# A change to a kernel

A Trainium2 kernel in raw Bass. Each change is traced through the code before it is run; then its result is given, and at the end why.

## The inputs

From the reference program:

~~~python
D_MODEL = 1024
BATCH = 1
SEQ = 2048
DEPTH = 1
D_MIX = D_MODEL
D_LRU = D_MIX // 2
D_HY = D_MIX - D_LRU
LRU_HEADS = 8
LRU_HEAD_DIM = D_LRU // LRU_HEADS
LRU_CONV = 4
LRU_C = 8.0
HY_ORDER = 2
HY_CONV = 3
HY_BANDS = 16
HY_EMB = 2 * HY_BANDS + 1
HY_FFN = 64
HY_FAST_DECAY_PCT = 0.3
HY_SLOW_DECAY_PCT = 1.5
HY_DECAY_TARGET = 1e-2
D_IN = 2 * D_LRU + (HY_ORDER + 1) * D_HY
N_GROUPS = 4
EXPERTS_PER_GROUP = 8
N_EXPERTS = N_GROUPS * EXPERTS_PER_GROUP
TOP_K = 2
D_EXPERT = D_MODEL // 2
MOE_BLOCK = 128
EPS = 1e-6
kernel_name = "hybrid_lru_hyena_hmoe_encoder"
~~~

The reference program's inputs, by name, type and shape:

~~~text
x: float32 [1, 2048, 1024]
norm_mix_g: float32 [1, 1024]
w_in: float32 [1, 1024, 2560]
lru_conv_w: float32 [1, 4, 512]
lru_conv_b: float32 [1, 512]
lru_wr_f: float32 [1, 8, 64, 64]
lru_br_f: float32 [1, 512]
lru_wi_f: float32 [1, 8, 64, 64]
lru_bi_f: float32 [1, 512]
lru_lambda_f: float32 [1, 512]
lru_wr_b: float32 [1, 8, 64, 64]
lru_br_b: float32 [1, 512]
lru_wi_b: float32 [1, 8, 64, 64]
lru_bi_b: float32 [1, 512]
lru_lambda_b: float32 [1, 512]
hy_conv_w: float32 [1, 3, 1536]
hy_conv_b: float32 [1, 1536]
hy_filt_w1: float32 [1, 33, 64]
hy_filt_b1: float32 [1, 64]
hy_filt_freq1: float32 [1, 64]
hy_filt_w2: float32 [1, 64, 64]
hy_filt_b2: float32 [1, 64]
hy_filt_freq2: float32 [1, 64]
hy_filt_w3: float32 [1, 64, 2048]
hy_skip: float32 [1, 2, 512]
grp_norm_lru_g: float32 [1, 512]
grp_norm_hy_g: float32 [1, 512]
w_out: float32 [1, 1024, 1024]
norm_ffn_g: float32 [1, 1024]
router_group_w: float32 [1, 1024, 4]
router_group_b: float32 [1, 4]
router_expert_w: float32 [1, 1024, 32]
router_expert_b: float32 [1, 32]
exp_w1: float32 [1, 32, 1024, 512]
exp_w3: float32 [1, 32, 1024, 512]
exp_w2: float32 [1, 32, 512, 1024]
norm_final_g: float32 [1024]
~~~

## The kernel

This version passes the check below. Parts that the changes do not touch are left out, as marked.

~~~python
import math
from contextlib import ExitStack
import numpy as np
import concourse.bass as bass
from concourse import mybir
from concourse.bass import ds
P = 128
SEQ, D = 2048, 1024
CH = 512
KC = D // P
CT = CH // P
NCHUNK = SEQ // 512
EPS = 1e-6
N = 2 * SEQ
R = 64
N1, N2 = P, N // P
HALF = N1 // 2
PAIRS = N2 // 2
NT = 16
N_GROUPS, PER_GROUP = 4, 8
N_EXP = N_GROUPS * PER_GROUP
D_EXP = 512
N_BLOCKS = SEQ * 2 // P + N_EXP
LEAD = 2
N_SLOTS = (LEAD + N_BLOCKS) * P
IDX_COLS = LEAD + N_BLOCKS + 2
F32, F16, I32 = mybir.dt.float32, mybir.dt.float16, mybir.dt.int32
# ... lines 28 to 31 left out
    def __init__(self, eng, sem, base=0):
        self.eng, self.sem, self.base, self.n = eng, sem, base, 0
# ... lines 34 to 37 left out
BASE = 16
# ... lines 39 to 55 left out
def in_place(nc, ctx, name, shape):
    offset = -(-nc.sbuf_base // 32) * 32
    low = ctx.enter_context(nc.sbuf_tensor(f"{name}_lo", shape, F32R))
    return low, nc.alloc_sbuf_tensor_at(f"{name}_raw", shape, F32, offset=offset)
def norm_and_filters(nc, dram, h_hi, h_lo, X, invn, ident, kst_out, marks):
    GROUPS = 4
# ... lines 62 to 65 left out
    with ExitStack() as ctx:
        sb = lambda name, shape, dt=F32: ctx.enter_context(nc.sbuf_tensor(name, shape, dt))
        sem = PhaseSemaphores(nc, ctx)
        feats_in, vec_in, w2_in, gain_in, ident_in, f_in = (sem(n, 0) for n in ("feats_in", "vec_in", "w2_in", "gain_in", "ident_in", "f_in"))
        x_in, dec_in = [sem(f"x_in{g}", 0) for g in range(GROUPS)], [sem(f"dec_in{s}", 0) for s in range(4)]
# ... lines 71 to 84 left out
        gain = sb("gain", [P, D])
# ... lines 86 to 97 left out
        pair = lambda name: ctx.enter_context(nc.psum_tensor(name, [P, 2, CH], F32))
        pk, pa = [pair("fk0"), pair("fk1")], [pair("fp0"), pair("fp1")]
        flat = [pk[n // 2][:, n % 2, :] for n in range(4)]
        junk = pa[1].rearrange("p a n -> p (a n)")
        per = NT // GROUPS
        FIRST = 6
        order = [*range(1, N2), 0]
# ... lines 105 to 157 left out
        def _(pe):
# ... lines 159 to 177 left out
            def generate(j):
                if j >= 2:
                    pe.wait_ge(k_ready, j - 1)
                for o in range(2):
                    for h in range(2):
                        rows, out = slice(R * h, R * h + R), slice(R * (h ^ o), R * (h ^ o) + R)
# ... lines 184 to 216 left out
        def _(act):
            for g in range(GROUPS):
                act.dma_start(X[:, g * per:(g + 1) * per, :], x_t[:, g * per:(g + 1) * per, :]).then_inc(x_in[g], 16)
            def square(first, last):
                for i in range(first, last):
                    if i % per == 0:
                        act.wait_ge(x_in[i // per], 16)
                    if i:
                        act.wait_ge(squares, i)
                    act.activation(junk, X[:, i, :], ACT.Square, accum_out=ssq[:, i:i + 1]).then_inc(squares, 1)
            def root(n):
# ... lines 228 to 330 left out
Q_CONV_W, Q_CONV_B, Q_BR, Q_BI, Q_LAM = 0, 4, (5, 7), (6, 8), (9, 10)
Q_HW, Q_HB, Q_GA, N_Q = 11, 20, 23, 25
Q_EXP = (25, 26)
def project_and_lru(nc, dram, h_hi, h_lo, invn, ident, ps, kst_out, marks):
    with ExitStack() as ctx:
        sb = lambda name, shape, dt=F32: ctx.enter_context(nc.sbuf_tensor(name, shape, dt))
        sem = PhaseSemaphores(nc, ctx)
# ... lines 338 to 341 left out
        exp_ready, tanh_ready, sqrt_ready, scanned, y_ready, y_out = (
# ... lines 343 to 358 left out
        I, Q = [spread_out.rearrange("p b l g n -> p (b l g n)"), hc[:, 1, :]], tst.rearrange("p t n -> p (t n)")
# ... lines 360 to 378 left out
        after = lambda f, n=3: 4 * f + n + 1
# ... lines 380 to 387 left out
        marks.update(weighed=weighed, xraw=xraw, WG=WG, fs=fs, mm_done=mm_done, evac=evac, tr_evac=tr_evac, xc_ready=xc_ready, sa_out=sa_out,
                     gates_done=after(gate_place[CT - 1] + 3), projected=after(place["g", CT - 1]),
                     last_chunk=lambda n: after(place["g", CT - 1], n))
        block = yield
        @block.sync
        def _(sp):
# ... lines 394 to 401 left out
            def store_y(c):
                sp.wait_ge(y_ready, c + 1)
                sp.dma_start(dram["YT"][:, :, c, :].rearrange("t p n -> p t n"), Q.rearrange("p (t n) -> p t n", n=P)).then_inc(y_out, 16)
            rows = [("lru_conv_w", Q_CONV_W), ("lru_conv_b", Q_CONV_B), ("lru_br_f", 5), ("lru_bi_f", 6),
# ... lines 406 to 449 left out
        def _(pe):
            def project(j):
                f, s = place[TILES[j]], j % 2
                pe.wait_ge(w_low, j + 1)
                for n in range(NCHUNK):
                    at_least(pe, evac, after(f - 1, n))
                    out = pj[n].rearrange("p (t q) -> p t q", q=P)
                    for k in range(KC):
                        cols = slice(k * P, k * P + P)
                        hi, lo = h_hi[:, 4 * n:4 * n + 4, cols], h_lo[:, 4 * n:4 * n + 4, cols]
# ... lines 460 to 475 left out
            def gate_quarters(c):
                pe.wait_ge(xc_ready, c + 1)
                pe.wait_ge(wg_in, 16 * 8 * (c + 1))
                for kind in range(2):
                    for n in range(NCHUNK):
# ... lines 481 to 483 left out
                        for d in range(2):
                            for h in range(2):
                                rows, out = halves[h], halves[h ^ d]
# ... lines 487 to 631 left out
        def _(dve):
# ... lines 633 to 676 left out
            def gate_result(c):
                by_row = lambda a: a.rearrange("p (n q) -> p n q", n=HALF)
                for n in range(NCHUNK):
                    rows = slice(n * HALF // NCHUNK, (n + 1) * HALF // NCHUNK)
# ... lines 681 to 743 left out
def conv(nc, dram, h_at, ps, kst_out, marks):
    with ExitStack() as ctx:
        sb = lambda name, shape, dt=F32: ctx.enter_context(nc.sbuf_tensor(name, shape, dt))
        sem = PhaseSemaphores(nc, ctx)
# ... lines 748 to 758 left out
        at = lambda name, shape, offset, dt=F32: nc.alloc_sbuf_tensor_at(name, shape, dt, offset=offset)
# ... lines 760 to 858 left out
        def _(pe):
# ... lines 860 to 883 left out
            def inverse(n):
# ... lines 885 to 936 left out
        def _(act):
# ... lines 938 to 948 left out
            def high(k):
                if k % 2 == 0:
                    act.wait_ge(wo_in[k // 2], 16)
                act.activation(w_hi[:, k, :], w_raw[:, k, :], ACT.Copy, scale=gAB[:, k // 4, k % 4:k % 4 + 1]).then_inc(w_high, 1)
# ... lines 953 to 962 left out
            for l in range(NT):
# ... lines 964 to 967 left out
                act.activation(spread_out[:, c % 3, l % 2 * 2, :], (pz, *pk)[l % 3][:, 0, :], ACT.Copy).then_inc(a_act, 1)
# ... lines 969 to 982 left out
        def _(dve):
# ... lines 984 to 1000 left out
            def low(k):
                dve.wait_ge(w_high, k + 1)
                dve.scalar_tensor_tensor(out=w_lo[:, k, :], in0=w_raw[:, k, :], scalar=gAB[:, k // 4, k % 4:k % 4 + 1], in1=w_hi[:, k, :].bitcast(F32),
                                         op0=ALU.mult, op1=ALU.subtract).then_inc(w_low, 1)
# ... lines 1005 to 1038 left out
    B, Inv = np.zeros((HALF, 2, N2, 2, N2)), np.zeros((HALF, 2, N2, 2, N2))
    for j in range(1, HALF):
        th = 2 * np.pi * m * j / N1
        F[:, 2 * j], F[:, 2 * j + 1] = np.cos(th), -np.sin(th)
        IA[2 * j], IA[2 * j + 1] = 2 * np.cos(th[:HALF]), -2 * np.sin(th[:HALF])
        th = 2 * np.pi * np.outer(n2, j + N1 * n(N2)) / N
# ... lines 1045 to 1050 left out
        th = 2 * np.pi * n2 * k / N
# ... lines 1052 to 1072 left out
def output_projection(nc, dram, ident, marks):
    NL = N_GROUPS + N_EXP
    with ExitStack() as ctx:
        sb = lambda name, shape, dt=F32: ctx.enter_context(nc.sbuf_tensor(name, shape, dt))
        sem = PhaseSemaphores(nc, ctx)
        stage_in, gate_in = [sem(f"stage5_in{s}", 0) for s in range(3)], [sem(f"gate5_in{s}", 0) for s in range(2)]
        y_in, x_in = [sem(f"y_in{s}", 0) for s in range(4)], [sem(f"x5_in{s}", 0) for s in range(2)]
# ... lines 1080 to 1089 left out
        LG, tables, next_phase = yield sem
# ... lines 1091 to 1093 left out
        X2 = sb("X2", [P, 4, D])
        rw, both = sb("rw", [P, KC, R]), sb("both", [P, NL])
        rb = sb("rb", [P, NL])
        gain = sb("gain_ffn", [P, D])
# ... lines 1098 to 1104 left out
        junk = sb("junk5", [P, D])
        st = sb("st5", [P, 2, 12])
        bank = lambda name: ctx.enter_context(nc.psum_tensor(name, [P, 512], F32))
# ... lines 1108 to 1115 left out
        def at_least(eng, s, count):
            if count > 0:
                eng.wait_ge(s, count)
        @block.sync
        def _(sp):
# ... lines 1121 to 1130 left out
            def load_x(t):
                at_least(sp, x2_ready, 2 * t - 2)
                for g in range(2):
                    sp.dma_start(xt[HALF * g:HALF * g + HALF, t % 2, :], x_t[t, g]).then_inc(x_in[t % 2], 16)
# ... lines 1135 to 1165 left out
            sp.wait_ge(table_in, 16 * len(tables))
        @block.gpsimd
        def _(pool):
            def order_quarters(t):
                pool.wait_ge(h_ready, t + 1)
                at_least(pool, h_out, 16 * t)
                pool.tensor_copy(h_quarters[:, :, :, :], h[:, t % 2, :].rearrange("p (q a k) -> p q k a", q=4, k=KC)).then_inc(quartered, 1)
# ... lines 1173 to 1185 left out
        def _(pe):
            def collect(t):
                pe.wait_ge(stage_in[t // 2 % 3], 16 * (t // 6) + 16)
                at_least(pe, zb_split, t)
                for g in range(2):
                    rows = slice(g * HALF, g * HALF + HALF)
# ... lines 1192 to 1212 left out
            def logits(n, tiles=slice(0, 2)):
# ... lines 1214 to 1217 left out
                for k in range(KC):
                    rows = slice(k % 2 * R, k % 2 * R + R)
# ... lines 1220 to 1266 left out
        def _(act):
            def first_half(t):
# ... lines 1269 to 1271 left out
                act.activation(sq[:, s, :], yt[:, t % 4, :], ACT.Square).then_inc(sq_ready, 1)
                at_least(act, projB, 2 * t - 2)
                act.activation(y_hi[:, s, 0, :], yt[:, t % 4, :], ACT.Copy).then_inc(ya_round, 1)
            def second_half(t):
# ... lines 1276 to 1280 left out
                act.activation(junk[:, 0:CH], z[:, s, :], ACT.Square, accum_out=st[:, s, 8:9]).then_inc(z_squared, 1)
                act.wait_ge(z_turned, t + 1)
                act.activation(y_hi[:, s, 1, :], pz[:, :], ACT.Copy).then_inc(zb_round, 1)
            def turned(t):
                for b in range(2):
                    act.wait_ge(tr, 2 * t + b + 1)
                    at_least(act, lg_mm, t // 2)
                    act.activation(hT[:, 4 * b:4 * b + 4, t % 2, :], by_k(pt[b]), ACT.Copy).then_inc(hT_ready, 1)
                act.wait_ge(quartered, t + 1)
                act.dma_start(dram["H2"][t * P:t * P + P, :], h_quarters.rearrange("p q k a -> p (q k a)")).then_inc(h_out, 16)
            def copy_logits(n):
                act.wait_ge(lg_mm, n + 1 + n // (NT // 2 - 1))
                at_least(act, folded, n)
                act.activation(lgS[:, :], lgT, ACT.Copy).then_inc(lg_copied, 1)
            first_half(0)
            second_half(0)
            for t in range(NT):
                s, q = t % 2, t % 4
                act.wait_ge(ms_inv, t + 1)
                act.activation(st[:, s, 4:6], st[:, s, 2:4], ACT.Sqrt).then_inc(rms_ready, 1)
# ... lines 1301 to 1308 left out
                act.dma_start(dram["X2"][t], X2[:, q, :]).then_inc(x2_out[q], 16)
                at_least(act, s2_ready, t)
                act.wait_ge(z_squared, min(t + 2, NT))
                act.activation(junk[:, :], X2[:, q, :], ACT.Square, accum_out=st[:, s, 9:10]).then_inc(s2_ready, 1)
                act.wait_ge(ms2_inv, t + 1)
                act.activation(st[:, s, 7:8], st[:, s, 6:7], ACT.Sqrt).then_inc(rs2, 1)
# ... lines 1315 to 1320 left out
        def _(dve):
            def add_bias(n):
                dve.wait_ge(folded, n + 1)
                dve.tensor_tensor(LG[:, 2 * n:2 * n + 2, :], pl, rb[:, :].unsqueeze(1).broadcast_to([P, 2, NL]), ALU.add).then_inc(lg_ready, 1)
# ... lines 1325 to 1331 left out
            def split_a(t):
# ... lines 1333 to 1335 left out
                dve.tensor_tensor(y_lo[:, s, 0, :], yt[:, t % 4, :], y_hi[:, s, 0, :].bitcast(F32), ALU.subtract).then_inc(ya_split, 1)
            def split_b(t):
                s = t % 2
                dve.wait_ge(zb_round, t + 1)
                dve.tensor_tensor(y_lo[:, s, 1, :], pz[:, :], y_hi[:, s, 1, :].bitcast(F32), ALU.subtract).then_inc(zb_split, 1)
# ... lines 1341 to 1343 left out
            for t in range(NT):
# ... lines 1345 to 1349 left out
                dve.tensor_scalar(st[:, s, 0:1], psq[:, 0:1], 1.0 / CH, EPS, ALU.mult, ALU.add).then_inc(ms, 1)
                dve.wait_ge(ms, t + 1)
                dve.reciprocal(st[:, s, 2:4], st[:, s, 0:2]).then_inc(ms_inv, 1)
# ... lines 1353 to 1355 left out
                dve.wait_ge(x_in[s], 32 * (t // 2) + 32)
# ... lines 1357 to 1377 left out
                dve.tensor_scalar(st[:, s, 10:11], st[:, s, 9:10], 1.0 / D, EPS, ALU.mult, ALU.add).then_inc(ms2, 1)
                dve.wait_ge(ms2, t + 1)
                dve.reciprocal(st[:, s, 6:7], st[:, s, 10:11]).then_inc(ms2_inv, 1)
# ... lines 1381 to 1385 left out
                dve.scalar_tensor_tensor(out=h[:, s, :], in0=X2[:, q, :], scalar=st[:, s, 7:8],
                                         in1=gain[:, :], op0=ALU.mult, op1=ALU.mult).then_inc(h_ready, 1)
            add_bias(NT // 2 - 1)
        yield
def route(nc, marks):
    NL = N_GROUPS + N_EXP
    FAR = 99.0
    with ExitStack() as ctx:
        sem = PhaseSemaphores(nc, ctx)
        steps, e_ready, exp_done, M_ready, counted = (sem(n) for n in ("r_steps", "e_ready", "exp_done", "M_ready", "counted"))
        place_ready, idx_mm, hit = sem("place_ready"), sem("idx_mm"), sem("hit")
        row_ready, col_ready, weight_mm = sem("row_ready"), sem("col_ready"), sem("weight_mm")
# ... lines 1398 to 1404 stand in the diff
            cursor[where] = offset + math.prod(shape[1:]) * (2 if dt == F16 else 4)
            return nc.alloc_sbuf_tensor_at(name, shape, dt, offset=offset)
        tri, ones, pos8, thr, tok, line, again, pad, quarter = (tables[n] for n in ("tri", "ones", "pos8", "thr", "tok", "line", "again", "pad", "quarter"))
        hit16, row16, col16 = (put("wy", n, [P, 2, NT, width], F16) for n, width in (("hit16", IDX_COLS), ("row16", P), ("col16", IDX_COLS)))
        row, col = put("wy", "row", [P, 2, NT, P], F32R), put("wy", "col", [P, 2, NT, 2, IDX_COLS], F32R)
        gates, g_hi, g_lo, slots = put("wy", "gates", [P, 2, NT]), put("wy", "g_hi", [P, 2, NT], F32R), put("wy", "g_lo", [P, 2, NT], F32R), put("wy", "slots", [P, 2, NT], I32)
        sb = lambda name, shape, dt=F32: put("xg", name, shape, dt)
        blank, token, pick = sb("blank", [P, IDX_COLS]), sb("token", [P, IDX_COLS], F16), sb("pick", [P, 4, 4, P // 4], F16)
# ... lines 1413 to 1418 left out
        M = [sb(f"M{i}", [P, NT, N_GROUPS, PER_GROUP]) for i in range(2)]
        Ms, tri16, ones16 = sb("Ms", [P, N_EXP, NT], F16), sb("tri16", [P, P], F16), sb("ones16", [P, P], F16)
        base, total = sb("base", [P, N_EXP * NT]), sb("total", [P, N_EXP])
        over = sb("over", [P, N_EXP, NT - 1])
        nb, cum = sb("nb", [P, N_EXP]), sb("cum", [P, N_EXP])
# ... lines 1424 to 1429 stand in the diff
        block = yield
        @block.gpsimd
        def _(pool):
            by_quarter = ident[:, :].rearrange("p (j b) -> p j b", j=4)
# ... lines 1434 to 1462 left out
        def _(act):
            act.activation(tri16[:, :], tri[:, :], ACT.Copy).then_inc(tables_ready, 1)
            act.activation(ones16[:, :], ones[:, :], ACT.Copy).then_inc(tables_ready, 1)
# ... lines 1466 to 1469 left out
            for c in range(2):
                act.wait_ge(hit, BASE + 2 * c + 2)
                act.activation(row[:, c, :, :], row16[:, c, :, :], ACT.Copy).then_inc(row_ready, 1)
        @block.vector
        def _(dve):
# ... lines 1475 to 1487 left out
            dve.tensor_tensor(e4[:, :, :], lg, over_last(m4[:, :], 4), ALU.subtract).then_inc(e_ready, 1)
# ... lines 1489 to 1493 left out
            dve.tensor_tensor(ex[:, :], m2[:, :], m1[:, :], ALU.subtract).then_inc(e_ready, 1)
# ... lines 1495 to 1529 left out
            for c in range(2):
                dve.tensor_tensor(hit16[:, c, :, :], across(line[:, 0:IDX_COLS], IDX_COLS), over_last(place[:, 0, c, :], IDX_COLS), ALU.is_equal).then_inc(hit, 1)
                dve.tensor_tensor(row16[:, c, :, :], across(line[:, :], P), over_last(place[:, 1, c, :], P), ALU.is_equal).then_inc(hit, 1)
                dve.wait_ge(hit, BASE + 2 * c + 2)
                dve.tensor_tensor(col16[:, c, :, :], hit16[:, c, :, :], over_last(tok[:, :], IDX_COLS), ALU.mult).then_inc(place_ready, 1)
            step(dve.tensor_copy(g_hi[:, :, :], gates[:, :, :]))
            step(dve.tensor_tensor(g_lo[:, :, :], gates[:, :, :], g_hi[:, :, :].bitcast(F32), ALU.subtract))
            def weigh(c, parts=(0, 1)):
                for part in parts:
                    g = (g_hi, g_lo)[part]
                    dve.tensor_tensor(col[:, c, :, part, :], hit16[:, c, :, :], over_last(g[:, c, :].bitcast(F32), IDX_COLS), ALU.mult).then_inc(col_ready, 1)
            weigh(0, (0,))
            dve.wait_ge(idx_mm, BASE + 1)
            dve.tensor_scalar(token[:, :], pr[:, 0:IDX_COLS], 1.0, 1.0, ALU.max, ALU.subtract).then_inc(token_ready, 1)
            step(dve.tensor_scalar(blank[:, :], pr[:, 0:IDX_COLS], 0.0, pad[:, 0:1], ALU.is_equal, ALU.mult))
            dve.scalar_tensor_tensor(out=spot[:, :], in0=pr[:, 0:IDX_COLS], scalar=-1.0, in1=blank[:, :], op0=ALU.add, op1=ALU.add).then_inc(idx_set, 1)
            dve.wait_ge(picked, BASE + 1)
# ... lines 1547 to 1552 stand in the diff
                dve.tensor_tensor(weight[:, :], weight[:, :], pw[:, IDX_COLS:2 * IDX_COLS], ALU.add).then_inc(weight_set, 1)
            marks["set_weight"] = set_weight
        yield
def experts(nc, dram, ident, marks):
    with ExitStack() as ctx:
        sb = lambda name, shape, dt=F32: ctx.enter_context(nc.sbuf_tensor(name, shape, dt))
        sem = PhaseSemaphores(nc, ctx)
        FT = D_EXP // P
        SLABS = KC + FT
# ... lines 1562 to 1576 stand in the diff
        marks["wh_at"] = -(-nc.sbuf_base // 32) * 32
        wh = [sb("wh_hi", [P, KC, D], F32R), sb("wh_lo", [P, KC, D], F32R)]
        marks["wy_at"] = nc.sbuf_base
# ... lines 1580 to 1591 stand in the diff
        py = [bank("pyy0"), bank("pyy1")]
        marks["banks"] = p1, p3, bank("pidx"), bank("pweights"), bank("pquarter")
        marks["ident"] = ident
        x_turned = xT.rearrange("p (j k b) -> p k j b", j=4, k=KC)
        by_part = lambda w, j: w[:, j:j + 2, :].rearrange("p t (c f) -> p c t f", c=2)
        by_j = lambda x: x.rearrange("p k (j b) -> p k j b", j=4)
        def per_block(eng, name, body, following=None, on=lambda e, r: None):
            B = eng.alloc_register(f"block_{name}")
            eng.reg_mov(B, 0)
            def blocks_of(e, r):
                n = eng.value_load(nblk[0:1, 0, ds(e, 1)], min_val=1, max_val=NT)
                with eng.Fori(0, n):
                    body(e, eng.snap(B))
                    on(e, r)
                    eng.reg_add(B, B, 1)
            with eng.Fori(0, N_EXP // 2 - (1 if following else 0)) as e2:
                for r in range(2):
                    blocks_of(e2 * 2 + r, r)
                    if following:
                        following(e2 * 2 + r + 1, eng.snap(B), 1 - r)
            if following:
                blocks_of(N_EXP - 2, 0)
                following(N_EXP - 1, eng.snap(B), 1)
                blocks_of(N_EXP - 1, 1)
            return eng.snap(B)
        def clear_results(dve):
            dve.memset(py[0][:, :], 0.0)
            dve.memset(py[1][:, :], 0.0).then_inc(y_done, 1)
        marks["clear_results"] = clear_results
        block = yield
        @block.sync
        def _(sp):
            with sp.Fori(0, N_EXP) as e:
                for pair in range(PAIRS):
                    if pair < D_PAIRS:
                        sp.wait_ge(lowered, BASE + (e - 1) * D_PAIRS + pair + 1)
                    else:
                        sp.wait_ge(lowered_last, BASE + e)
                    j = 2 * pair
                    if pair < H_PAIRS:
                        for c, name in enumerate(("exp_w1", "exp_w3")):
                            src = dram[name].rearrange("o e (p k) f -> p (o e) k f", p=P)[:, ds(e, 1), j:j + 2]
                            sp.dma_start(slabs[:, pair, c], src.rearrange("p a k f -> p (a k) f")).then_inc(raw_in[pair], 16)
                    else:
                        for k in (j - KC, j - KC + 1):
                            src = dram["exp_w2"].rearrange("o e (k p) f -> p (o e) k f", p=P)[:, ds(e, 1), k]
                            sp.dma_start(raw[:, KC + k, :], src.rearrange("p a f -> p (a f)")).then_inc(raw_in[pair], 16)
        @block.gpsimd
        def _(pool):
            def gather_first():
                for j in range(4):
                    pool.indirect_dma_start(out=xg[:, j, :], out_offset=None, in_=quarter_rows,
                                            in_offset=bass.IndirectOffsetOnAxis(ap=idx[:, j, LEAD:LEAD + 1], axis=0)).then_inc(xg_in, 16)
            def gather(B):
                pool.tensor_copy(cur[:, :], idx[:, :, ds(B + LEAD, 1)].rearrange("p j a -> p (j a)")).then_inc(idx_ready, 1)
                pool.wait_ge(idx_ready, BASE + B)
                pool.sem_inc(pool_passed, 1)
                for j in range(4):
                    pool.indirect_dma_start(out=xg[:, j, :], out_offset=None, in_=quarter_rows,
                                            in_offset=bass.IndirectOffsetOnAxis(ap=cur[:, j:j + 1], axis=0)).then_inc(xg_in, 16)
            def gather_after(B):
                pool.wait_ge(trx, BASE + B + 1)
                pool.wait_ge(xg_in, B * 64 + 64)
                gather(B + 1)
            def scatter(B):
                pool.wait_ge(y_evac, BASE + B + 1)
                pool.tensor_copy(cur_spot[:, :], spot[:, ds(B, 1)]).then_inc(spot_ready, 1)
                pool.wait_ge(spot_ready, BASE + B + 1)
                pool.sem_inc(pool_passed, 1)
                pool.indirect_dma_start(out=rows, out_offset=bass.IndirectOffsetOnAxis(ap=cur_spot[:, :], axis=0),
                                        in_=yb[:, :], in_offset=None, compute_op=ALU.add).then_inc(y_out, 16)
            def split_last(e, B, r):
                pool.wait_ge(rounded, BASE + e * PAIRS + PAIRS)
                hi, lo = (v[:, r * FT + 2:r * FT + 4, :] for v in wy)
                pool.tensor_tensor(lo, raw[:, SLABS - 2:SLABS, :], hi.bitcast(F32), ALU.subtract).then_inc(lowered_last, 1)
            def added(B):
                pool.wait_ge(y_out, B * 16 + 16)
                pool.sem_inc(y_added, 1)
            rows = dram["X2"].rearrange("t p d -> (t p) d")
            quarter_rows = dram["H2"].rearrange("t (q d) -> (t q) d", q=4)
            pool.wait_ge(marks["idx_set"], BASE + 2)
            gather_first()
            gather_after(0)
            split_last(0, 0, 0)
            def body(e, B):
                scatter(B)
# ... lines 1678 to 1689 stand in the diff
            pe.reg_mov(e1, 0)
            pe.reg_mov(place1, 0)
            def products(acc, hi, lo, k, whi, wlo, n):
                for i, (x, w) in enumerate(((hi, whi), (hi, wlo), (lo, whi))):
                    mm = pe.matmul(acc[:, :], x[:, k, :], w, start=(k == 0 and i == 0), stop=(k == n - 1 and i == 2))
# ... lines 1695 to 1699 left out
            def y(B):
                e, place = pe.snap(e1), pe.snap(place1)
                pe.wait_ge(alo_ready, BASE + B + 1)
                pe.wait_ge(y_evac, BASE + B + 1)
                for k in range(FT):
                    if k == 0:
                        pe.wait_ge(lowered, BASE + e * D_PAIRS + D_PAIRS)
                    elif k == 2:
                        pe.wait_ge(lowered_last, BASE + e + 1)
# ... lines 1709 to 1714 left out
            def body(e, B):
                pe.wait_ge(a_ready, BASE + B + 1)
                for k in range(KC):
                    if k % 4 == 0:
                        pe.wait_ge(xlo_ready, BASE + B * 2 + k // 4 + 1)
                    if k % 2 == 0:
                        pe.wait_ge(lowered, BASE + e * D_PAIRS + k // 2 + 1)
                    for acc, cols in ((p1, slice(0, D_EXP)), (p3, slice(D_EXP, 2 * D_EXP))):
                        mm = products(acc, x_hi, x_lo, k, wh[0][:, k, cols], wh[1][:, k, cols], KC)
                    mm.then_inc(used, 1)
# ... lines 1725 to 1732 left out
        def _(act):
            def split_x(B):
                act.wait_ge(trx, BASE + B + 1)
                for h in range(2):
                    some = slice(4 * h, 4 * h + 4)
                    act.activation(by_j(x_hi[:, some, :]), x_turned[:, some], ACT.Copy).then_inc(xhi_ready, 1)
# ... lines 1739 to 1749 stand in the diff
                    j = 2 * pair
                    act.wait_ge(raw_in[pair], BASE + (e + 1) * 32)
                    if pair < H_PAIRS:
                        act.wait_ge(used, BASE + B * KC + j + 2 - KC)
                        act.activation(by_part(wh[0], j), slabs[:, pair], ACT.Copy).then_inc(rounded, 1)
                    else:
                        act.wait_ge(y_done, BASE + B + 1)
                        act.activation(wy[0][:, r * FT + j - KC:r * FT + j - KC + 2, :], raw[:, j:j + 2, :], ACT.Copy).then_inc(rounded, 1)
            split_w(0, 0, 0, range(H_PAIRS))
# ... lines 1759 to 1765 stand in the diff
            def body(e, B):
                split_a(B)
                store_y(B)
                act.wait_ge(used, BASE + B * KC + KC)
                act.wait_ge(a_ready, BASE + B + 1)
                act.activation(s1[:, :], p1[:, :], ACT.Silu).then_inc(s_ready, 1)
# ... lines 1772 to 1780 stand in the diff
                for h in range(2):
                    some = slice(4 * h, 4 * h + 4)
                    dve.wait_ge(xhi_ready, BASE + B * 2 + h + 1)
                    dve.tensor_tensor(by_j(x_lo[:, some, :]), x_turned[:, some], by_j(x_hi[:, some, :]).bitcast(F32), ALU.subtract).then_inc(xlo_ready, 1)
            def turn(B):
                dve.wait_ge(xg_in, B * 64 + 64)
                dve.wait_ge(xhi_ready, BASE + B * 2)
                dve.wait_ge(xlo_ready, BASE + B * 2)
                dve.transpose(xT[:, :], xg.rearrange("p j d -> p (j d)")).then_inc(trx, 1)
                dve.wait_ge(trx, BASE + B + 1)
            def split_a(B):
                dve.wait_ge(ahi_ready, BASE + B + 1)
                dve.tensor_tensor(a_lo[:, :, :], pta.rearrange("p (k n) -> p k n", k=FT), a_hi[:, :, :].bitcast(F32), ALU.subtract).then_inc(alo_ready, 1)
            def split_w(e, B, r, some=range(D_PAIRS)):
                for pair in some:
                    j = 2 * pair
                    dve.wait_ge(rounded, BASE + e * PAIRS + pair + 1)
                    if pair < H_PAIRS:
                        dve.tensor_tensor(by_part(wh[1], j), slabs[:, pair], by_part(wh[0], j).bitcast(F32), ALU.subtract).then_inc(lowered, 1)
                    else:
                        hi, lo = (v[:, r * FT + j - KC:r * FT + j - KC + 2, :] for v in wy)
                        dve.tensor_tensor(lo, raw[:, j:j + 2, :], hi.bitcast(F32), ALU.subtract).then_inc(lowered, 1)
            dve.memset(a[:, :], 0.0).then_inc(a_ready, 1)
            split_w(0, 0, 0, range(2))
            turn(0)
            split_x(0)
            split_w(0, 0, 0, range(2, H_PAIRS))
            marks["set_weight"]()
            split_w(0, 0, 0, range(H_PAIRS, D_PAIRS))
            def body(e, B):
# ... lines 1811 to 1815 left out
                split_x(B + 1)
            split_a(per_block(dve, "dve", body, split_w))
        yield
def final_norm(nc, dram, marks):
    with ExitStack() as ctx:
# ... lines 1821 to 1836 stand in the diff
                    sp.dma_start(gain[:, :], dram["norm_final_g"].partition_broadcast(P)).then_inc(gain_in, 16)
            for t in range(NT):
                sp.wait_ge(o_ready, t + 1)
                for g in range(2):
                    sp.dma_start(out_t[t, g], x[HALF * g:HALF * g + HALF, t, :]).then_inc(o_out, 16)
            sp.wait_ge(o_out, 32 * NT)
# ... lines 1843 to 1858 stand in the diff
                dve.wait_ge(squared, t + 1)
                dve.tensor_scalar(st[:, t, 1:2], st[:, t, 0:1], 1.0 / D, EPS, ALU.mult, ALU.add).then_inc(mean, 1)
# ... lines 1861 to 1874 stand in the diff
    return dict(tri=np.triu(np.ones((P, P), np.float32), 1), ones=np.ones((P, P), np.float32),
                pos8=np.broadcast_to(np.arange(8, dtype=np.float32) - 99, (P, 8)).copy(),
                thr=np.broadcast_to(P * np.arange(1, NT, dtype=np.float32), (P, NT - 1)).copy(),
                tok=(tau[None] * P + p[:, None] + 1).astype(np.float32), pad=(SEQ + 1 + p[:, None]).astype(np.float32), quarter=(p[:, None] // 32).astype(np.float32), line=np.broadcast_to(np.arange(P, dtype=np.float32), (P, P)).copy(),
                again=np.broadcast_to(np.tile((tau > 0).astype(np.float32), N_EXP), (P, N_EXP * NT)).copy())
def build(nc, dram):
    for name, shape, dt in (("L", [2, P, NT, CH], F32), ("YT", [NT, P, CT, P], F32), ("KA", [2, P, N2, CH], F32), ("SA", [2, P, N2, CH], F32), ("SI", [2, P, N2, CH], F32),
                            ("H2", [SEQ, D], F32), ("X2", [NT + 1, P, D], F32)):
        dram[name] = nc.dram_tensor(f"scratch_{name}", shape, dt, kind="Internal").ap()
    with ExitStack() as ctx:
        sb = lambda stack, name, shape, dt=F32: stack.enter_context(nc.sbuf_tensor(name, shape, dt))
# ... lines 1886 to 1889 left out
        marks = {"pool_dma": [carried(n, 0) for n in ("pt_swapped", "xc_exchanged", "exchanged")]}
        with ExitStack() as phase:
# ... lines 1892 to 1903 left out
            filters.send((project_sem, convolve_sem))
# ... lines 1905 to 1911 left out
            convolve.send(output_sem)
            with nc.Block() as block:
                project.send(block)
                convolve.send(block)
            next(convolve, None)
            next(project, None)
        weight, spot = sb(ctx, "weight", [P, IDX_COLS]), sb(ctx, "spot", [P, IDX_COLS], I32)
        nblk = sb(ctx, "nblk", [P, 2, N_EXP], I32)
        xt_at = -(-nc.sbuf_base // 32) * 32
        LG = sb(ctx, "LG", [P, NT, N_GROUPS + N_EXP])
# ... lines 1922 to 1936 stand in the diff
            expert.send(block)
            final.send(block)
        for p in (final, expert, routing):
            next(p, None)
_INS = ["x", "norm_mix_g", "w_in", "lru_conv_w", "lru_conv_b", "lru_wr_f", "lru_br_f", "lru_wi_f", "lru_bi_f", "lru_lambda_f",
# ... lines 1942 to 1945 left out
def kernel(**inputs):
# ... lines 1947 to 1951 left out
    arrays, dram = {}, {}
    tables = {**transform_tables(), **routing_tables()}
# ... lines 1954 to 1956 left out
        dram[name] = nc.dram_tensor(f"in_{name}_dram", a.shape, _mybir.dt.from_np(a.dtype), kind="ExternalInput").ap()
# ... lines 1958 to 1961 left out
~~~

## The check

Each version is built for the chip and then run in the instruction-level simulator with its race detector on. The run must end, and the outputs must be finite and agree with the reference within bounds. A version can fail by a data race, a semaphore race, a deadlock, NaN or inf, wrong values, a read of memory that it has not written, or a refusal by the build. The simulator fills memory that was never written with NaN and refuses most reads of bytes that still belong to an earlier tile.

## Change 1, to the kernel above

~~~diff
--- before.py
+++ after.py
@@ -1398,7 +1398,7 @@
         idx_set, weight_set = sem("idx_set"), sem("weight_set")
         token_ready, picked, tables_ready, pick_ready = sem("token_ready"), sem("picked"), sem("tables_ready"), sem("pick_ready")
         marks.update(idx_set=idx_set, weight_mm=weight_mm, weight_set=weight_set)
-        LG, weight, idx, spot, nblk, tables = yield sem
+        LG, weight, idx, spot, nblk, tables, late_row, late_out = yield sem
         cursor = dict(wy=marks["wy_at"], xg=marks["xg_at"])
         def put(where, name, shape, dt=F32):
             offset = -(-cursor[where] // 32) * 32
@@ -1424,6 +1424,7 @@
         pos = sb("pos", [P, NT, N_EXP])
         sl = sb("sl", [P, 2, NT])
         ex, one1 = sb("ex", [P, NT]), sb("one1", [P, NT])
+        late_tile = put("wy", "late_tile", [P, IDX_COLS], I32)
         assert cursor["wy"] <= marks["wy_end"] and cursor["xg"] <= marks["xg_end"]
         pp, pt, pr, pw, pq = marks["banks"]
         ident = marks["ident"]
@@ -1547,6 +1548,11 @@
             dve.tensor_scalar(idx.rearrange("p j n -> p (j n)"), pq[:, 0:4 * IDX_COLS], quarter[:, 0:1], None, ALU.add).then_inc(idx_set, 1)
             weigh(0, (1,))
             weigh(1)
+            dve.wait_ge(idx_set, BASE + 2)
+            step(dve.tensor_scalar(late_row[:, :], spot[:, :], SEQ - 1, None, ALU.min))
+            step(dve.tensor_scalar(late_out[:, :], late_row[:, :], HALF - 1, 5, ALU.bitwise_and, ALU.logical_shift_left))
+            step(dve.tensor_scalar(late_tile[:, :], late_row[:, :], 6, None, ALU.arith_shift_right))
+            dve.tensor_tensor(late_out[:, :], late_out[:, :], late_tile[:, :], ALU.add).then_inc(weight_set, 1)
             def set_weight():
                 dve.wait_ge(weight_mm, BASE + 1)
                 step(dve.tensor_copy(weight[:, :], pw[:, 0:IDX_COLS]))
@@ -1562,15 +1568,17 @@
         PAIRS, H_PAIRS = SLABS // 2, KC // 2
         raw_in = [sem(f"raw_in{r}") for r in range(PAIRS)]
         pool_passed, act_passed = sem("pool_passed"), sem("act_passed")
-        xg_in, y_out, all_added = sem("xg_in", 0), sem("ye_out", 0), sem("all_added", 0)
-        marks["all_added"] = all_added
+        xg_in, y_out, mostly_added = sem("xg_in", 0), sem("ye_out", 0), sem("mostly_added", 0)
+        marks["mostly_added"] = mostly_added
         rounded, lowered, lowered_last, used = sem("w_rnd"), sem("w_low"), sem("w_low_last"), sem("w_used")
         D_PAIRS = PAIRS - 1
         spot_ready, y_added = sem("spot_ready"), sem("y_added")
+        late_ready, late_in, late_stored = sem("late_ready"), [sem(f"late_in{i}", 0) for i in range(2)], sem("late_stored", 0)
+        marks["late_in"] = late_in
         idx_ready, trx, xhi_ready, xlo_ready = sem("idx_ready"), sem("trx"), sem("xhi_ready"), sem("xlo_ready")
         s_ready, a_ready, tra, ahi_ready, alo_ready, y_done, y_evac = (
             sem(n) for n in ("s_ready", "a_ready", "tra", "ahi_ready", "alo_ready", "y_done", "y_evac"))
-        nblk, idx, spot, weight, xT = yield sem
+        nblk, idx, spot, weight, xT, late_row, late_out = yield sem
         marks["raw_at"] = -(-nc.sbuf_base // 32) * 32
         raw = sb("w_raw", [P, SLABS, D])
         slabs = raw.rearrange("p s d -> p (s d)").rearrange("p (r c t f) -> p r c t f", c=2, t=2, f=D_EXP)
@@ -1580,12 +1588,14 @@
         wy = [sb("wy_hi", [P, 2 * FT, D], F32R), sb("wy_lo", [P, 2 * FT, D], F32R)]
         marks["wy_end"] = nc.sbuf_base
         cur, cur_spot = sb("curidx", [P, 4], I32), sb("curspot", [P, 1], I32)
+        cur_late = sb("curlate", [P, 2, 3], I32)
         marks["xg_at"] = nc.sbuf_base
         xg = sb("xg", [P, 4, D // 4])
+        x_hi_at = -(-nc.sbuf_base // 32) * 32
         x_hi, x_lo = sb("x_hi", [P, KC, P], F32R), sb("x_lo", [P, KC, P], F32R)
         s1, a = sb("s1", [P, D_EXP]), sb("a", [P, D_EXP])
         a_hi, a_lo = sb("a_hi", [P, FT, P], F32R), sb("a_lo", [P, FT, P], F32R)
-        yb = sb("yb", [P, D])
+        yb, yb_last = sb("yb", [P, D]), nc.alloc_sbuf_tensor_at("yb_last", [P, D], F32, offset=x_hi_at)
         marks["xg_end"] = nc.sbuf_base
         bank = lambda name: ctx.enter_context(nc.psum_tensor(name, [P, 512], F32))
         p1, p3, pta = bank("p1"), bank("p3"), bank("pta")
@@ -1678,12 +1688,33 @@
                 gather_after(B + 1)
                 added(B)
             B = per_block(pool, "pool", body, split_last)
-            for last in range(2):
-                scatter(B + last)
-                added(B + last)
-            pool.sem_inc(all_added, 1)
+            pool.wait_ge(used, BASE + B * KC)
+            pool.sem_inc(mostly_added, 1)
             pool.wait_ge(xg_in, B * 64 + 128)
             pool.sem_inc(pool_passed, 1)
+            pool.wait_ge(marks["weight_set"], BASE + 2)
+            for last in range(2):
+                for i, rows_of in enumerate((late_row, late_out, spot)):
+                    pool.tensor_copy(cur_late[:, last, i:i + 1], rows_of[:, ds(B + last, 1)]).then_inc(late_ready, 1)
+            for t in range(NT):
+                pool.wait_ge(marks["x_in"][t], 16)
+            pool.wait_ge(late_ready, BASE + 6)
+            for last, y in enumerate((yb, yb_last)):
+                pool.wait_ge(y_evac, BASE + B + last + 1)
+                pool.sem_inc(pool_passed, 1)
+                pool.indirect_dma_start(out=rows, out_offset=bass.IndirectOffsetOnAxis(ap=cur_late[:, last, 2:3], axis=0),
+                                        in_=y[:, :], in_offset=None, compute_op=ALU.add).then_inc(y_out, 16)
+            pool.wait_ge(y_out, B * 16 + 32)
+            pool.sem_inc(pool_passed, 1)
+            for last in range(2):
+                pool.indirect_dma_start(out=marks["x_late"][:, last, :], out_offset=None, in_=rows,
+                                        in_offset=bass.IndirectOffsetOnAxis(ap=cur_late[:, last, 0:1], axis=0)).then_inc(late_in[last], 16)
+            pool.wait_ge(marks["o_out"], 32 * NT)
+            for last in range(2):
+                pool.wait_ge(marks["late_normed"], last + 1)
+                pool.indirect_dma_start(out=dram["out"].rearrange("o t d -> (o t) d"), out_offset=bass.IndirectOffsetOnAxis(ap=cur_late[:, last, 1:2], axis=0),
+                                        in_=marks["x_late"][:, last, :], in_offset=None).then_inc(late_stored, 16)
+            pool.wait_ge(late_stored, 32)
         @block.tensor
         def _(pe):
             e1, place1 = pe.alloc_register("expert1"), pe.alloc_register("place1")
@@ -1739,11 +1770,14 @@
             def split_a(B):
                 act.wait_ge(tra, BASE + B + 1)
                 act.activation(a_hi[:, :, :], pta.rearrange("p (k n) -> p k n", k=FT), ACT.Copy).then_inc(ahi_ready, 1)
-            def store_y(B):
+            def store_y(B, out=yb):
                 act.wait_ge(y_done, BASE + B + 1)
-                act.wait_ge(y_added, BASE + B)
+                if out is yb:
+                    act.wait_ge(y_added, BASE + B)
+                else:
+                    act.wait_ge(xlo_ready, BASE + B * 2)
                 for c in range(2):
-                    copy = act.activation(yb[:, c * 512:(c + 1) * 512], py[c][:, :], ACT.Copy, scale=weight[:, ds(B, 1)])
+                    copy = act.activation(out[:, c * 512:(c + 1) * 512], py[c][:, :], ACT.Copy, scale=weight[:, ds(B, 1)])
                 copy.then_inc(y_evac, 1)
             def split_w(e, B, r, some=range(PAIRS)):
                 for pair in some:
@@ -1759,7 +1793,7 @@
             split_x(0)
             act.wait_ge(marks["weight_mm"], BASE + 1)
             split_w(0, 0, 0, range(H_PAIRS, PAIRS))
-            act.wait_ge(marks["weight_set"], BASE + 1)
+            act.wait_ge(marks["weight_set"], BASE + 2)
             act.wait_ge(a_ready, BASE + 1)
             act.activation(s1[:, 0:1], a[:, 0:1], ACT.Silu).then_inc(act_passed, 1)
             act.wait_ge(act_passed, BASE + 1)
@@ -1772,9 +1806,8 @@
                 split_x(B + 1)
             B = per_block(act, "act", body, split_w)
             split_a(B)
-            for last in range(2):
-                store_y(B + last)
-            act.sem_inc(act_passed, 1)
+            store_y(B)
+            marks["store_last"] = lambda: store_y(B + 1, yb_last)
         @block.vector
         def _(dve):
             def split_x(B):
@@ -1821,16 +1854,20 @@
         sem = PhaseSemaphores(nc, ctx)
         gain_in, o_out = sem("gain8_in", 0), sem("o_out", 0)
         x_in = [sem(f"x8_in{t}", 0) for t in range(NT)]
-        squared, mean, inverse, root, o_ready = (sem(n, 0) for n in ("f_squared", "f_mean", "f_inverse", "f_root", "f_out"))
+        squared, mean, inverse, root, o_ready, late_normed = (sem(n, 0) for n in ("f_squared", "f_mean", "f_inverse", "f_root", "f_out", "late_normed"))
+        marks.update(x_in=x_in, o_out=o_out, late_normed=late_normed)
         yield sem
         at = lambda name, shape, offset: nc.alloc_sbuf_tensor_at(name, shape, F32, offset=offset)
         x, junk = at("xfin", [P, NT, D], marks["wh_at"]), at("junk8", [P, 2, D], marks["raw_at"])
-        gain, st = at("gain_fin", [P, D], marks["raw_at"] + 8 * D), at("st8", [P, NT, 4], marks["raw_at"] + 12 * D)
+        gain, st = at("gain_fin", [P, D], marks["raw_at"] + 8 * D), at("st8", [P, NT + 2, 4], marks["raw_at"] + 12 * D)
+        marks["x_late"] = x_late = at("x_late", [P, 2, D], marks["raw_at"] + 16 * D)
+        tile = lambda t: x[:, t, :] if t < NT else x_late[:, t - NT, :]
         out_t = dram["out"].rearrange("o (n l g) d -> l g n (o d)", g=2, l=NT)
+        STORE = 5
         block = yield
         @block.sync
         def _(sp):
-            sp.wait_ge(marks["all_added"], 1)
+            sp.wait_ge(marks["mostly_added"], 1)
             for t in range(NT):
                 sp.dma_start(x[:, t, :], dram["X2"][t]).then_inc(x_in[t], 16)
                 if t == 0:
@@ -1843,16 +1880,20 @@
         @block.scalar
         def _(act):
             def square(t):
-                act.wait_ge(x_in[t], 16)
+                act.wait_ge(x_in[t] if t < NT else marks["late_in"][t - NT], 16)
                 if t >= 2:
                     act.wait_ge(squared, t - 1)
-                act.activation(junk[:, t % 2, :], x[:, t, :], ACT.Square, accum_out=st[:, t, 0:1]).then_inc(squared, 1)
+                act.activation(junk[:, t % 2, :], tile(t), ACT.Square, accum_out=st[:, t, 0:1]).then_inc(squared, 1)
             square(0)
-            for t in range(NT):
-                if t + 1 < NT:
+            for t in range(NT + 2):
+                if t == STORE:
+                    marks["store_last"]()
+                if t + 1 < NT + 2 and t + 1 != NT:
                     square(t + 1)
                 act.wait_ge(inverse, t + 1)
                 act.activation(st[:, t, 3:4], st[:, t, 2:3], ACT.Sqrt).then_inc(root, 1)
+                if t + 1 == NT:
+                    square(NT)
         @block.vector
         def _(dve):
             def invert(t):
@@ -1861,14 +1902,16 @@
                 dve.wait_ge(mean, t + 1)
                 dve.reciprocal(st[:, t, 2:3], st[:, t, 1:2]).then_inc(inverse, 1)
             invert(0)
-            for t in range(NT):
-                if t + 1 < NT:
+            for t in range(NT + 2):
+                if t + 1 < NT + 2 and t + 1 != NT:
                     invert(t + 1)
                 dve.wait_ge(root, t + 1)
                 if t == 0:
                     dve.wait_ge(gain_in, 16)
-                dve.scalar_tensor_tensor(out=x[:, t, :], in0=x[:, t, :], scalar=st[:, t, 3:4], in1=gain[:, :],
-                                         op0=ALU.mult, op1=ALU.mult).then_inc(o_ready, 1)
+                dve.scalar_tensor_tensor(out=tile(t), in0=tile(t), scalar=st[:, t, 3:4], in1=gain[:, :],
+                                         op0=ALU.mult, op1=ALU.mult).then_inc(o_ready if t < NT else late_normed, 1)
+                if t + 1 == NT:
+                    invert(NT)
         yield
 def routing_tables():
     tau, p = np.arange(NT), np.arange(P)
@@ -1922,15 +1965,16 @@
         tables = {name: sb(ctx, f"{name}_table", list(dram[name].shape)) for name in ("tri", "ones", "pos8", "thr", "tok", "quarter", "line", "again", "pad")}
         xT = nc.alloc_sbuf_tensor_at("xT", [P, D], F32, offset=xt_at)
         idx = nc.alloc_sbuf_tensor_at("idx", [P, 4, IDX_COLS], I32, offset=xt_at + 4 * D)
-        assert xt_at + 4 * D + 16 * IDX_COLS <= nc.sbuf_base - 32
+        late_row, late_out = (nc.alloc_sbuf_tensor_at(n, [P, IDX_COLS], I32, offset=xt_at + 4 * D + -(-16 * IDX_COLS // 32) * 32 + i * -(-4 * IDX_COLS // 32) * 32) for i, n in enumerate(("late_row", "late_out")))
+        assert xt_at + 4 * D + 24 * IDX_COLS + 96 <= nc.sbuf_base
         routing, expert, final = route(nc, marks), experts(nc, dram, ident, marks), final_norm(nc, dram, marks)
         last_sems = [next(p) for p in (routing, expert, final)]
         output.send((LG, tables, last_sems))
         with nc.Block() as block:
             output.send(block)
         next(output, None)
-        expert.send((nblk, idx, spot, weight, xT))
-        routing.send((LG, weight, idx, spot, nblk, tables))
+        expert.send((nblk, idx, spot, weight, xT, late_row, late_out))
+        routing.send((LG, weight, idx, spot, nblk, tables, late_row, late_out))
         next(final)
         with nc.Block() as block:
             routing.send(block)
~~~

### Trace

1. Hunks, in order.
- `route` receives `late_row` and `late_out`, and places `late_tile` in the `wy` area.
- DVE computes both late tables from `spot`. `weight_set` now gets two increments.
- `experts` swaps `all_added` for `mostly_added` and adds `late_ready`, `late_in[2]`, `late_stored`, `cur_late`, and `yb_last` over `x_hi`.
- The Pool tail loses `scatter`/`added` for the last two slots. It gains two adds into X2, two gathers into `x_late` and two scatters into `out`.
- ACT `store_y` takes an output, its weight wait becomes `BASE + 2`, and the last store moves into the final norm at t = 5.
- `final_norm` runs NT + 2 = 18 tiles, with a larger `st8` and `x_late` at `raw_at + 16 * D`.
- `build` places the two tables at fixed offsets.

2. Fixed offsets from `xt_at`: IDX_COLS = 2 + 64 + 2 = 68. LG takes 0..2304, tri ends at 2816, ones 3328, pos8 3360, thr 3424, tok 3488, quarter 3520, line 4032, again 6080, pad 6112. `idx` takes 4096..5184, `late_row` 5184..5456, `late_out` 5472..5744. Both new tables lie over `again`, which `idx` already overlays in part, and clear of `pad`. The assert needs 4096 + 1632 + 96 = 5824, which fits. The reader of `again` is left out.

3. `late_tile`: the printed `wy` puts total 4352 + 8192 + 4352 + 16384 + 17408 + 512 = 51200 bytes, and 272 more stays below 65536. It falls in slot 4 of `wy_lo`, which DVE itself overwrites later; DVE's own `step` wait in `set_weight` comes between and covers that.

4. SBUF total: raw 49152, wh 65536 and wy 65536 make 180224. xg 4096, x_hi/x_lo 8192, s1/a 4096, a_hi/a_lo 4096 and yb 4096 make 204800. The persistent tensors are weight 288, spot 288, nblk 256, the LG and table area 6112 and ident 512, so 212256. cur, curspot and curlate add 96, giving 212352 against about 212,800. Tensors in the left-out lines are unknown. The growth is 32 bytes and no printed line puts it over.

5. Is the row arithmetic right? A row r = 128t + 64g + n goes to output token 32n + 2t + g. The code forms `(r & 63) << 5` plus `r >> 6`, and r >> 6 = 2t + g. For r = 200: t = 1, g = 1, n = 8, token 259, and 8·32 + 3 = 259. A blank spot is SEQ + p, clipped to 2047, whose final value is then stored more than once with the same data. `spot` is read after `idx_set` reaches BASE + 2. The table values hold.

6. `weight_set`: the late sum gives BASE + 1 and `set_weight` gives BASE + 2. ACT and Pool both wait for BASE + 2. Had ACT kept BASE + 1 it would have read `weight` too early; the edited line closes that.

7. Early final loads. With nb blocks, the body has called `added` for slots 0..nb-1. `pool.wait_ge(used, BASE + B * KC)` then shows PE has finished its wh reads. `xfin` is 65536 bytes, exactly wh. Junk covers raw slabs 0 and 1, gain slab 2, st slab 3 and `x_late` slabs 4 and 5. PE waited for `lowered` on pairs 0..3, so slabs 0..7 have been read. Slabs 8..11, still possibly in use, are untouched.

8. `yb_last` over `x_hi`: both are 4096 bytes. DVE's last `split_x(nb)` reads `x_hi` and brings `xlo_ready` to BASE + 2nb + 2. `store_y(nb + 1, yb_last)` waits for BASE + 2(nb + 1), the same number. The PE reads precede the `y_done` it also waits for. Slot nb goes to `yb` after `y_added` reaches BASE + nb, which the body supplies.

9. Deadlock? Squares 0..5 need only the SP loads, which need `mostly_added`. At t = 5 ACT waits for y_done BASE + nb + 2, which needs `store_y(nb)` and DVE `split_a`, both already issued. Pool collects all sixteen `x_in`, then `y_evac`. At t = 15 ACT runs `square(16)` on `late_in[0]` and DVE runs `invert(16)`. At t = 16 `square(17)` and `invert(17)` follow, with `inverse` at 17 already set. At t = 17 nothing new is squared. The chain ends.

10. X2 loads against late adds: Pool waits `x_in[t]` for every t before its first late add. The late gathers wait for `y_out` at 16nb + 32, the full count. The `out` scatters wait for `o_out` at 32·16. Accesses by different queues are ordered.

11. Are the two late adds ordered with each other? Before, `scatter(B)`, `added(B)`, `scatter(B + 1)` put `pool.wait_ge(y_out, B * 16 + 16)` between them. Now the loop waits only for `y_evac` at nb + 1 and nb + 2, then issues an add from `yb` and an add from `yb_last`. `y_evac` comes from ACT; the second store waits for `xlo_ready` and `y_done`, neither of which depends on `y_out` at `B * 16 + 16`. The first `y_out` wait comes after both are issued.

12. Can they touch the same rows? The last two blocks may belong to experts 30 and 31, and a token may choose both. Blanks do so without any such token: in both blocks, partition p maps to row SEQ + p of the extra X2 tile. The Trainium skill's DMA page says that two DMAs through one engine are not ordered, and that an accumulate's read and later write can lose another accumulate's write even from the same ring. So nothing shown orders these writes.

13. The two `out` scatters are also issued with only `late_normed` between them. They can share a token or row 2047. The values are equal, yet the writes are unordered.

14. Weighing. Layout, arithmetic, weight counts and the wait graph hold on the printed lines. The outstanding fault is the pair of late read-modify-write scatters into X2, met first, with the pair of `out` scatters after it. A simulator that executes each DMA whole would give right values, so the forecast is a reported data race rather than wrong numbers. The doubt is whether the detector treats one Pool queue as ordered.

Verdict before the run: it fails with a data race (chance of passing: 42 in 100).

### Result

The version failed with a data race.

~~~text
RaceCondition: Single-core race (core 0)
READ(scratch_X2) without proper synchronization with prior op WRITE(scratch_X2) that updates ye_out to 784, but this READ only waited on ye_out >= 768 since its last clear or decrement (8 increments before that are not counted). Both are SDMA packets (numbered per (queue, engine) ring, over the whole run, in the order their producers registered them): prior is packet #262 on SWDGE queue 0 (qPoolDynamic) engine 0; current is packet #263 on SWDGE queue 0 (qPoolDynamic) engine 8: different SDMA engines of one queue, and nothing but a waited semaphore orders packets across engines. Remedy: wait th [cut]
Prior Instruction I-10488 :  PL DMACopy out=[dt.float32@scratch_X2_set:[[1024, 2176], [1, 1024]]] in=[dt.float32@yb_set:[[1024, 128], [1, 1024]], dt.int32@curlate_set+2:[[6, 128], [1, 1]], R[Pool_last_index_10486]] queue=qPoolDynamic mode=Copy oob_is_err=True cce_op=AluOpType.add single_packet=False ant_dge_precooked=False  update:S[ye_out]+=16
Current Instruction I-10495 :  PL DMACopy out=[dt.float32@scratch_X2_set:[[1024, 2176], [1, 1024]]] in=[dt.float32@yb_last_9648_set:[[1024, 128], [1, 1024]], dt.int32@curlate_set+5:[[6, 128], [1, 1]], R[Pool_last_index_10493]] queue=qPoolDynamic mode=Copy oob_is_err=True cce_op=AluOpType.add single_packet=False ant_dge_precooked=False  update:S[ye_out]+=16
~~~

## Trying a fix

Steps 11 and 12 found it: with B = 48, the add from `yb` raises ye_out to 784, while the add from `yb_last` waited only on 768. Engines 0 and 8 are unordered. The repair waits between the adds; step 13's two `out` scatters get the same cure.

~~~diff
--- before.py
+++ after.py
@@ -1702,4 +1702,5 @@
             for last, y in enumerate((yb, yb_last)):
                 pool.wait_ge(y_evac, BASE + B + last + 1)
+                pool.wait_ge(y_out, B * 16 + 16 * last)
                 pool.sem_inc(pool_passed, 1)
                 pool.indirect_dma_start(out=rows, out_offset=bass.IndirectOffsetOnAxis(ap=cur_late[:, last, 2:3], axis=0),
@@ -1713,4 +1714,6 @@
             for last in range(2):
                 pool.wait_ge(marks["late_normed"], last + 1)
+                if last:
+                    pool.wait_ge(late_stored, 16)
                 pool.indirect_dma_start(out=dram["out"].rearrange("o t d -> (o t) d"), out_offset=bass.IndirectOffsetOnAxis(ap=cur_late[:, last, 1:2], axis=0),
                                         in_=marks["x_late"][:, last, :], in_offset=None).then_inc(late_stored, 16)
~~~

The second add now waits for `y_out` at 784, and the second `out` scatter for 16. Each count comes from a DMA already issued, so neither wait closes a cycle, and no space is added. The main doubt is a hidden fault: blanks clipped to row 2047 repeat one `out` row within a single scatter, with equal data, which the detector may still report. A pass is more likely than not. Chance of passing: 76 in 100.

The patched version passed the check.

The run confirms that the ordered tail passes, and no report came for the repeated row 2047; the patched version was not run on a chip. The first hunk cures the reported fault and gives up the overlap of the two late adds. Its wait at `last` = 0 repeats what `added` already supplied. The `late_stored` wait gives up the overlap of the `out` scatters; no run tested it alone, so its need is not proven.

## Why change 1 failed

The deciding rule is in the message (only a waited semaphore orders packets across engines) and in the Trainium skill's DMA page: an accumulate reads its destination and writes it later, so a write landing in between is lost. The old tail had `added(B + last)` after each `scatter`, and that wait was the protection.

On a chip, a token in both late blocks could lose an addend. Overlap only on blank rows would be harmless, since `late_row` is clipped to `SEQ - 1`. Whether this input shares a token is not printed. Chip behaviour: not run.

The trace in hindsight. Step 11 decided it: "The first `y_out` wait comes after both are issued". Step 12 supplied the skill's rule on accumulates. The recount agrees: `late_out` ends at 5744 and the `wy` total is 51200. The result settles step 14's doubt: being on one Pool queue does not order packets that run on different DMA engines. Step 13's pair, the `out` scatters, was not reached by the failing run; the patched version orders them with `pool.wait_ge(late_stored, 16)`. Step 2 left the reader of `again` open, and step 4's space total rested on left-out lines; the patched version passed with both as they were.

To carry over. When a change removes a wait between two DMAs that may touch the same bytes, and at least one of them writes or accumulates there, check that the first one's full completion count is still waited on before the second is issued. A wait on the source buffer's producer, where that producer has not itself waited for that count, or a total wait after the loop, does not order them.
